# A change to a kernel

A Trainium2 kernel in Tile. Each change is traced through the code before it is run; then its result is given, and at the end why.

## The inputs

From the reference program:

~~~python
D_MODEL = 1024
BATCH = 1
SEQ = 512
DEPTH = 2
D_PLE = 256
D_LRU = 3 * D_MODEL // 4
D_RET = 3 * D_MODEL // 4
D_SGU = D_MODEL // 2
D_MIX = D_LRU + D_RET + D_SGU
LRU_BLOCKS = 8
LRU_BLOCK_DIM = D_LRU // LRU_BLOCKS
CONV_WIDTH = 4
LRU_C = 8.0
RET_HEADS = 6
RET_HEAD_DIM = D_RET // RET_HEADS
RET_CHUNK = 128
ROPE_BASE = 10000.0
SGU_GROUPS = 4
SGU_GROUP_DIM = D_SGU // SGU_GROUPS
SGU_CHUNK = 128
D_IN = 2 * D_LRU + 4 * D_RET + 3 * D_SGU
EPS = 1e-6
_first_inputs = first_inputs
_narrow_inputs = first_inputs
DEPTH_2 = 1
GRID_W = 64
CTX_LEN = 256
HEAD_DIM = 128
N_Q_HEADS = 4
N_KV_HEADS = 2
Q_PER_KV = N_Q_HEADS // N_KV_HEADS
ATTN_WIDTH = N_Q_HEADS * HEAD_DIM
KV_WIDTH = N_KV_HEADS * HEAD_DIM
AXIS_DIM = HEAD_DIM // 2
ROPE_THETA = 10000.0
Q_BLOCK = 128
CONV_WIDTH_2 = D_MODEL - ATTN_WIDTH
CONV_K = 3
MIX_WIDTH = ATTN_WIDTH + CONV_WIDTH_2
Q_END = ATTN_WIDTH
K_END = Q_END + KV_WIDTH
KV_END = K_END + KV_WIDTH
CB_END = KV_END + CONV_WIDTH_2
N_EXPERTS = 32
def setup_inputs(seed=0):
    out = dict(first_inputs(seed))
    for name, value in second_inputs(seed + 1).items():
        if name != "x":
            out[name + "_2"] = value
    return out
def setup_inputs(seed=0):
    import zlib
    import numpy as np
    out = dict(_drawn_inputs(seed))
    spreads = {}
    factors = {'lru_b_a': 4.919,
     'lru_b_x': 2.79,
     'g_norm2_2': 3.917,
     'g_q_2': 2.812,
     'b_router_2': 4.48,
     'b_gate_up_2': 6.141,
     'b_down_2': 22.208}
    for name, (base, spread) in spreads.items():
        noise = np.random.default_rng([zlib.crc32(name.encode()), seed]).standard_normal(out[name].shape)
        drawn = base * np.exp(spread * noise) if base else spread * noise
        out[name] = __import__('jax').numpy.asarray(drawn.astype(out[name].dtype))
    for name, factor in factors.items():
        out[name] = (out[name] * factor).astype(out[name].dtype)
    return out
~~~

## The kernel

This version passes the check below. Parts that the changes do not touch are left out, as marked.

~~~python
import math
from contextlib import ExitStack, contextmanager
import numpy as np
import concourse.bass as bass
import concourse.tile as tile
from concourse import mybir
from concourse._compat import with_exitstack
F32 = mybir.dt.float32
F32R = mybir.dt.float32r
I32 = mybir.dt.int32
U32 = mybir.dt.uint32
AF = mybir.ActivationFunctionType
OP = mybir.AluOpType
PSUM = bass.MemoryType.PSUM
DRAM = bass.MemoryType.DRAM
EPS = 1e-6
T = 512
D = 1024
# ... lines 19 to 28 stand in the diff
def _reg(name, n):
    global _NCOL
    _COLS[name] = (_NCOL, n)
    _NCOL += n
for _l in range(2):
    for _n, _k in (("mix_norm", 8), ("conv_w", 24), ("conv_b", 6), ("b_a", 6), ("b_x", 6),
                   ("ret_norm", 6), ("ple_norm", 8)):
# ... lines 36 to 47 left out
C_XL, C_GL, C_Q, C_K, C_V, C_G, C_U, C_VS, C_GS = 0, 6, 12, 18, 24, 30, 36, 40, 44
C2_Q, C2_K, C2_V, C2_CB, C2_CC, C2_CX = 0, 4, 6, 8, 12, 16
LRU_TILES = [(0, 0), (0, 1), (1, 0), (1, 1), (1, 2), (2, 1), (2, 2)]
HPERM = np.array([a * 64 + h * 32 + j for h in range(2) for a in range(2) for j in range(32)])
# ... lines 52 to 126 left out
    perm = np.concatenate([128 * h + HPERM for h in range(6)])
# ... lines 128 to 158 left out
    rt = np.zeros((128, 128 + 128 + 32 + 4 + 128 + 32), f)
# ... lines 160 to 164 left out
    tok = j + 128 * np.arange(4)[None, :]
# ... lines 166 to 168 left out
class Kern:
    def __init__(self, tc, ctx, d):
        self.tc, self.nc, self.ctx, self.d = tc, tc.nc, ctx, d
        self.const = ctx.enter_context(tc.tile_pool(name="const", bufs=1))
        self.small = ctx.enter_context(tc.tile_pool(name="small", bufs=2))
# ... lines 174 to 183 left out
    def trp(self, name="trp"):
        return self.ps.tile([128, T], F32, name=name, tag="tr", bufs=2)
    def weight_order(self):
        for l in range(2):
            for g in range(2):
                X, G = ([("w1", l, c0 + 3 * g + c) for c in range(3)] for c0 in (C_XL, C_GL))
# ... lines 190 to 221 left out
            hi = self.wsp.tile([128, 1024], F32R, name="wh", tag="wh")
# ... lines 223 to 226 left out
    def weights(self, key, m=128, held=0):
# ... lines 228 to 238 left out
    def split(self, src, hi, lo):
        ins = self.nc.scalar.activation(hi, src, AF.Copy).ins
        self.nc.vector.tensor_sub(lo, src, hi.bitcast(F32))
        return ins
    def rsqrt(self, src, n, scale=None, x=None):
        nc = self.nc
        y = self.small.tile([128, 8], F32, name="ry", tag="ry")[:, :n]
        t = self.small.tile([128, 8], F32, name="rt", tag="rt")[:, :n]
# ... lines 247 to 250 left out
        for _ in range(3):
# ... lines 252 to 262 left out
    def bcast(self, nat, out, nblk=4, p=None):
# ... lines 264 to 269 left out
        for hf in range(2):
# ... lines 271 to 281 left out
        self.ident = c.tile([128, 128], F32, name="ident")
# ... lines 283 to 288 left out
        self.rt = c.tile([128, 452], F32, name="rt")
        self.vals = c.tile([128, 4, 32, 4], F32R, name="vals")
        self.pos = c.tile([128, 4, 32], F32, name="pos")
        self.cmax = c.tile([128, 1], I32, name="cmax")
        self.cnt = c.tile([128, 32], F32, name="cnt")
        self.mod = c.tile([128, 2, 48], F32, name="mod")
# ... lines 295 to 320 left out
        nc.sync.dma_start(pi_, bass.AP(tensor=d["pos"].tensor, offset=d["pos"].offset, ap=[[0, 128], [1, T]]))
# ... lines 322 to 345 left out
    def norm(self, gain, late=False):
# ... lines 347 to 358 left out
        nat = self.small.tile([128, 4], F32, name="nat", tag="nat")
# ... lines 360 to 367 left out
    def square_sum(self, ss, h, k, scale=1.0, n=T):
# ... lines 369 to 377 left out
        steps = iter(between)
# ... lines 379 to 406 left out
        big = lambda dt=F32: self.tl("l", dt, [128, 3, T])
# ... lines 408 to 535 left out
        rows = self.tl("l", shape=[128, 3, T])
# ... lines 537 to 584 left out
    def out_part(self, tiles, mix, per, scale=None, each=None):
        nk = len(mix)
        for t, key in enumerate(tiles):
# ... lines 588 to 605 left out
        y, nat, rs = self.norm(f"mix_norm{l}")
# ... lines 607 to 631 left out
        sg = self.sgu(l, y, rs, nat, filler)
# ... lines 633 to 712 left out
        nc.scalar.activation(yh, t, AF.Identity, bias=b)
# ... lines 714 to 792 left out
        wk = self.context_kv()
# ... lines 794 to 853 left out
    def scores(self, q, kv, P, early=False):
        nc = self.nc
        X = mybir.AxisListType.X
        scale = 128 ** -0.5
        kt = self.kt[kv]
        for b in range(4):
# ... lines 860 to 869 left out
            st = self.small.tile([128, 8], F32, name="ast", tag="ast")
# ... lines 871 to 898 left out
    def router(self):
        nc, tc, d = self.nc, self.tc, self.d
        X = mybir.AxisListType.X
        a2 = self.modcols("a2", "g_norm2", 0, 32)
        rt = self.rt
# ... lines 904 to 918 left out
        shift, scale = ([self.tl(n) for _ in range(2)] for n in "FE")
# ... lines 920 to 931 left out
        for k in range(8):
            h = self.h[k]
            with tc.high_priority(60):
# ... lines 935 to 937 left out
                yh, yl = (self.tl("mix", F32R) for _ in range(2))
                g = a2[:, k:k + 1]
                nc.scalar.activation(yh, h, AF.Copy, scale=g)
                low = nc.vector.scalar_tensor_tensor(yl, h, g, yh.bitcast(F32), op0=OP.mult, op1=OP.subtract).ins
# ... lines 942 to 944 left out
            if k % 2 == 0:
                raw.append(self.wst.tile([128, 4, 256], F32, name="raw", tag="w") if k < 4 else
                           self.tl("v", shape=[128, 4, 256]))
            p = self.acc("hT")
            for b in range(4):
                nc.tensor.transpose(p[:, b * 128:(b + 1) * 128], h[:, b * 128:(b + 1) * 128], self.ident)
            hr = self.hr[:, :, k * 128:(k + 1) * 128]
            nc.scalar.activation(hr, p.rearrange("p (b f) -> p b f", b=4), AF.Copy)
            nc.gpsimd.tensor_mul(raw[-1][:, :, (k % 2) * 128:(k % 2) * 128 + 128], hr,
# ... lines 954 to 960 stand in the diff
        nc.scalar.activation(ls[:32], pl, AF.Copy)
        pt = self.trp("lt")
        for b in range(4):
            nc.tensor.transpose(pt[:, b * 32:(b + 1) * 32], ls[:32, b * 128:(b + 1) * 128], self.ident[:32, :32])
        lg = lgp[:, :, :32]
        B4 = [128, 4, 32]
        mx = self.small.tile([128, 4, 8], F32, name="mx8")
        nc.vector.tensor_mul(lg, pt[:, :128].rearrange("p (b e) -> p b e", b=4), nat[:, :, None].to_broadcast(B4))
        nc.vector.tensor_add(lg, lg, lb[:, None, :].to_broadcast(B4))
# ... lines 970 to 983 left out
        pos = self.pos
# ... lines 985 to 989 left out
        G = self.tl("E")[:, :128].rearrange("p (b e) -> p b e", b=4)
# ... lines 991 to 1016 left out
    def rows_pools(self):
        self.early.close()
        pool = lambda name, bufs: self.tc.tile_pool(name=name, bufs=bufs, reuse_waits="tile")
        self.xgp = self.moe_pools.enter_context(pool("mxg", 2))
        self.wsts = 3 * [self.moe_pools.enter_context(pool("mwa", 3))]
        self.wsts += [self.moe_pools.enter_context(pool("mw", 1))]
        self.hrow = self.moe_pools.enter_context(ExitStack())
        self.hr = self.hrow.enter_context(pool("mhr", 1)).tile([128, 4, D], F32, name="hr")
    def dense(self):
        nc, tc, d = self.nc, self.tc, self.d
        self.hpool = self.ctx.enter_context(tc.tile_pool(name="hp", bufs=8))
        self.moe_pools = ExitStack()
        with ExitStack() as c:
            right = lambda name, bufs=1: c.enter_context(tc.tile_pool(name=name, bufs=bufs, side="right"))
            self.wst = right("wst", 3)
            late = right("late")
# ... lines 1033 to 1056 left out
    def gu(self, name):
        return self.ps.tile([128, T], F32, name=name, tag="gu", bufs=4)
    def dn(self, name):
        return self.ps.tile([128, T], F32, name=name, tag="dn", bufs=2)
    def slot_columns(self, pool, sl, n, tag="", wide=True):
        nc = self.nc
        t = pool.tile([128, n], F32, name="st", tag="st", bufs=2)
        idx = pool.tile([128, n], I32, name="si", tag=f"si{tag}", bufs=2)
        gate = pool.tile([128, n], F32, name="sg", tag=f"sg2{tag}", bufs=2)
        nc.vector.scalar_tensor_tensor(t, sl[:, :, 1], -65536.0, sl[:, :, 0], op0=OP.mult, op1=OP.add)
        nc.vector.tensor_scalar(idx, t, 65536.0, None, op0=OP.add)
        nc.vector.tensor_add(gate, sl[:, :, 2], sl[:, :, 3])
        if wide:
            return idx, gate
        get = pool.tile([128, 1], I32, name="sn", tag="sn", bufs=2)
        put = pool.tile([128, n], I32, name="sp", tag="sp", bufs=2)
        for h in range(2):
            nc.vector.tensor_scalar(get[64 * h:64 * h + 64], t[64 * h:64 * h + 64, h:h + 1], 65536.0, None, op0=OP.add)
        nc.vector.tensor_scalar(put, t, 2.0, self.odd, op0=OP.mult, op1=OP.add)
        return idx, gate, get, put
    def rows(self, idx):
        return bass.IndirectOffsetOnAxis(ap=idx.bitcast(U32), axis=0)
    def accumulate(self, y, idx, h=1):
        self.nc.gpsimd.indirect_dma_start(out=self.x_d.rearrange("t (h c) -> (t h) c", h=h), out_offset=self.rows(idx),
                                          in_=y, in_offset=None, bounds_check=T * h - 1, oob_is_err=False,
                                          compute_op=OP.add)
    def wload(self, src):
        i = self.nw
        self.nw += 1
        w = self.wsts[i % 8].tile([128, 2048], F32, name="w", tag="w", bufs=1 if i % 8 in (3, 7) else 3)
        self.lastw = self.nc.sync.dma_start(w, src).ins
        return w
    def wsplit(self, src):
        i = self.ns
        self.ns += 1
# ... lines 1092 to 1098 stand in the diff
        for _ in range(n):
            key = next(self.wides, None)
            if key:
                self.ready[key] = self.wsplit(self.tile_of(*key))
    def wide_tiles(self):
        late = []
        for r, narrow in ORDER:
            if narrow:
                yield from late
                late = []
            else:
                yield from (("wgu", r, t) for t in range(4))
                yield from late
                yield from (("wgu", r, t) for t in range(4, 8))
                yield from (("wdn", r, t) for t in range(2))
                late = [("wdn", r, t) for t in range(2, 4)]
    def expert_weights(self, *key):
        return self.ready.pop(key) if key in self.ready else self.wload(self.tile_of(*key))
    @contextmanager
    def in_order(self):
        tc = self.tc
        block = tc.nc.cur_bb.bb
        first = block.instructions[-1]
# ... lines 1122 to 1124 left out
        last = {}
        for i in traced[start:]:
            if i.engine in last:
                tc.add_manual_dep(i, last[i.engine], mybir.DependencyInfo(
# ... lines 1129 to 1138 left out
    def behind(self, first):
        with ExitStack() as c:
            for ins in first:
                c.enter_context(self.tc.issue_after(ins))
            yield
    def residual(self):
        nc, wk = self.nc, self.work
        st = wk.tile([128, D], F32, name="bst", tag="ye", bufs=2)
# ... lines 1147 to 1159 left out
        gt = self.work2.tile([128, T], F32R, name="gT", tag="gT")
        p = self.dn("gT")
        for b in range(4):
            nc.tensor.transpose(p[:96, b * 128:(b + 1) * 128], gn[:, b], self.ident)
        nc.scalar.activation(gt[:96], p[:96], AF.Copy)
        for b in range(4):
            rows = slice(b * 128, (b + 1) * 128)
            for h in range(2):
                p = self.dn("xt")
                nc.tensor.matmul(p, gt[:96, rows], gb[h][:96], start=True, stop=True)
                x = self.hr[:, b, h * 512:h * 512 + 512]
                nc.vector.tensor_add(x, x, p)
            nc.gpsimd.dma_start(self.x_d[rows], self.hr[:, b])
        self.hrow.close()
        self.xp = self.moe_pools.enter_context(self.tc.tile_pool(name="mx", bufs=1, reuse_waits="tile"))
# ... lines 1175 to 1206 stand in the diff
        nc.vector.tensor_scalar(adj, self.rank, NW - 0.5, 64.0, op0=OP.is_gt, op1=OP.mult)
        nc.vector.tensor_add(self.cnt, self.cnt, adj)
        cm = wk.tile([128, 1], F32, name="cm")
        nc.vector.reduce_max(cm, self.cnt, axis=X)
        nc.vector.tensor_copy(self.cmax, cm)
        self.tok = wk.tile([128, 4, 2], F32, name="tok")
        nc.vector.tensor_copy(self.tok[:, :, 0], rt[:, 288:292])
        nc.vector.memset(self.tok[:, :, 1], 1.0)
        self.adj = adj
    def narrow_consts(self):
        nc = self.nc
        v = self.vals.bitcast(F32)
        self.pg = self.xp.tile([128, 3, 4, 32], F32, name="pg")
        nc.vector.tensor_copy(self.pg[:, 0], self.pos)
        for c in range(2):
            nc.vector.tensor_copy(self.pg[:, 1 + c], v[:, :, :, 2 + c])
        nc.vector.tensor_add(self.pos, self.pos, self.adj[:, None, :].to_broadcast([128, 4, 32]))
# ... lines 1224 to 1294 stand in the diff
        xg = self.xg.pop(r)
        xs = [], []
        for hf in range(2):
            with self.tc.high_priority(0 if r else AHEAD):
                p = self.trp("xT")
                for k in range(4):
                    c = (4 * hf + k) * 128
                    nc.tensor.transpose(p[:, k * 128:(k + 1) * 128], xg[:, c:c + 128], self.ident)
                p = p.rearrange("p (k s) -> p k s", k=4)
                if narrow:
                    t = self.xp.tile([128, 4, 128], F32, name="xn", tag="xn", bufs=4)
                    nc.scalar.activation(t, p, AF.Copy)
                    for q in range(2):
                        xs[q].extend(t[:, k, 64 * q:64 * q + 64] for k in range(4))
                else:
                    t = [self.hpool.tile([128, 4, 128], F32R, name="x", tag="h", bufs=8) for _ in range(2)]
                    self.split(p, *t)
                    for i in range(2):
                        xs[i].extend(t[i][:, k] for k in range(4))
            yield
        if narrow:
            self.xs[r], self.xs[r + 1] = xs
        else:
            self.xs[r] = xs
    def gate_up(self, r, hf, fill):
        nc = self.nc
        xh, xl = self.xs[r]
        pg, pl = self.gu("pg"), self.gu("pl")
        for t in range(4):
            wh, wl = (w.rearrange("p (k h c) -> p k h c", k=2, h=2) for w in self.expert_weights("wgu", r, 4 * hf + t))
            for s in range(2):
                k = 2 * t + s
                for x, w in ((xh, wh), (xl, wh), (xh, wl)):
                    first = k == 0 and x is xh and w is wh
# ... lines 1329 to 1340 left out
    def activate(self, r, hf, pg, pl):
        nc = self.nc
        sg = self.early.tile([128, T], F32, name="sg", tag="sg")
# ... lines 1344 to 1350 left out
    def narrow_gate_up(self, r, fill):
# ... lines 1352 to 1354 left out
        pg, pl = self.gu("pg"), self.gu("pl")
        for t in range(4):
# ... lines 1357 to 1364 left out
            if t == 3:
                for h, p in enumerate((pg, pl)):
                    for c in range(2):
                        nc.tensor.matmul(p[64 * c:64 * c + 64], self.rsel[:, h, r:r + 1].bitcast(F32).to_broadcast([128, 64]),
                                         self.bias[:, c * 512:c * 512 + 512].bitcast(F32), start=False, stop=True,
                                         skip_group_check=True)
            fill(t)
        self.activate(r, 0, pg, pl)
    def act_rows(self, r, hf, narrow):
        wk = self.work
        act = self.acts.pop((r, hf))
        p = self.trp("aT")
        for k in range(4):
            self.nc.tensor.transpose(p[:, k * 128:(k + 1) * 128], act[:, k * 128:(k + 1) * 128], self.ident)
        p = p.rearrange("p (k s) -> p k s", k=4)
        if narrow:
            a = wk.tile([128, 4, 128], F32, name="an", tag="ah", bufs=2)
            self.nc.scalar.activation(a, p, AF.Copy)
            self.at[r, hf] = a
            return
# ... lines 1385 to 1391 stand in the diff
        ah, al = self.at.pop((r, hf))
        for t in range(2):
            wh, wl = (w.rearrange("p (k c) -> p k c", k=2) for w in self.expert_weights("wdn", r, 2 * hf + t))
            for s in range(2):
                k = 2 * t + s
                for a, w in ((ah, wh), (ah, wl), (al, wh)):
                    for n in range(2):
                        nc.tensor.matmul(self.pd[n], a[:, k], w[:, s, n * 512:(n + 1) * 512],
# ... lines 1400 to 1405 stand in the diff
        for n in range(2):
            c = slice(n * 512, (n + 1) * 512)
            nc.vector.scalar_tensor_tensor(y[:, c], self.pd[n], self.gate[r], self.g2[:, c], op0=OP.mult, op1=OP.mult)
        self.accumulate(y, self.idx[r])
    def narrow_down(self, r):
        nc, wk = self.nc, self.work
        pd = self.dn("pd")
        a = self.at.pop((r, 0))
        for t in range(4):
            w = self.expert_weights("wdn", r, t).rearrange("p (k c) -> p k c", k=2)
            for s in range(2):
                k = 2 * t + s
                for n in range(2):
                    nc.tensor.matmul(pd[64 * n:64 * n + 64], a[:, k % 4, k // 4 * 64:k // 4 * 64 + 64],
# ... lines 1420 to 1459 stand in the diff
                    if h == 0:
                        nc.gpsimd.tensor_mul(x, x, gf[:, hi])
            with self.tc.high_priority(AHEAD):
                nc.vector.tensor_add(ms[:, 0], ms[:, 0], ms[:, 1])
                r = self.rsqrt(ms[:, 0], 2, 1.0 / D)
            for i in range(2):
                for h in range(2):
                    b = 2 * g + i
                    x, rb = self.xr[h][b], r[:, i:i + 1]
                    if h == 0:
                        nc.scalar.activation(x, x, AF.Copy, scale=rb)
                    else:
                        nc.vector.scalar_tensor_tensor(x, x, rb, gf[:, 512:], op0=OP.mult, op1=OP.mult)
                    nc.sync.dma_start(self.out[b * 128:(b + 1) * 128, halves[h][0]], x)
    def gate_rows(self, g2):
        self.row_bcast(self.mod[:, 0, 40:48], [g2[:, h * 512:(h + 1) * 512] for h in range(2)])
    def expert_consts(self):
        nc = self.nc
        self.sig7 = self.work2.tile([128, 1], F32, name="sig7", bufs=1)
        nc.vector.memset(self.sig7, 7.0)
        nc.scalar.activation(self.sig7, self.sig7, AF.Sigmoid, scale=1.702)
        self.g2 = self.work2.tile([128, D], F32, name="g2")
        self.gate_rows(self.g2)
    def expert_bias(self, pool):
        nc, d = self.nc, self.d
        self.bias = pool.tile([128, 1024], F32R, name="bias")
        self.sel = self.const.tile([128, 2, 32], F32R, name="sel")
        nc.gpsimd.memset(self.sel.bitcast(F32), 0.0)
        st = self.wsts[3].tile([128, 2048], F32, name="bst", tag="w", bufs=1)[:, :1024]
        one = self.one = self.const.tile([128, 1], F32, name="one")
        for h in range(2):
            nc.vector.memset(one[64 * h:64 * h + 64], float(h))
            for r in (64 * h, 64 * h + 32):
# ... lines 1493 to 1501 stand in the diff
            pool = lambda name, bufs=1: c.enter_context(tc.tile_pool(name=name, bufs=bufs, side="right",
                                                                     reuse_waits="tile"))
            late = pool("mlate")
            self.work = late
            self.early = pool("mearly", 2)
            self.work2 = pool("mwork")
            first = pool("mwfirst")
            self.whs = [first, self.early, self.early]
# ... lines 1510 to 1552 stand in the diff
                    self.narrow_gate_up(r, lambda t: fill(t, 0))
                    act = r, 0, 1
                else:
                    self.gate_up(r, 0, lambda t: fill(t, 0))
                if down:
                    down[0](*down[1:])
                if not narrow:
# ... lines 1560 to 1566 stand in the diff
            self.act_rows(*act)
            down[0](*down[1:])
    def overflow(self, out):
        nc, tc, d = self.nc, self.tc, self.d
        pos_d = nc.dram_tensor("pos_rows", [32, 128, 4], F32, kind="Internal").ap()
        val_d = nc.dram_tensor("val_rows", [32, 128, 16], F32, kind="Internal").ap()
        n = nc.values_load(self.cmax[0:1, 0:1], min_val=0, max_val=T)
        with tc.If(n > CAP):
            with ExitStack() as c:
                wk = c.enter_context(tc.tile_pool(name="ow", bufs=1))
# ... lines 1577 to 1579 left out
                nc.vector.tensor_copy(pe, self.pos.rearrange("p b e -> p e b"))
                ve = wk.tile([128, 32, 4, 4], F32, name="ve")
                nc.vector.tensor_copy(ve, self.vals.bitcast(F32).rearrange("p b e c -> p e b c"))
                nc.sync.dma_start(pos_d.rearrange("e p b -> p e b"), pe)
                nc.sync.dma_start(val_d.rearrange("e p c -> p e c"), ve.rearrange("p e b c -> p e (b c)"))
                with tc.For_i(0, 32) as e:
                    one = bass.ds(e, 1)
# ... lines 1587 to 1590 left out
                    def rows(name, src, m):
                        return load(name, [128, m], src[one].to_broadcast([128, m]))
# ... lines 1593 to 1595 left out
                    gu = [load(f"gu{t}", [128, 2048], d["wgu"][one, t].rearrange("e p c -> (e p) c")) for t in range(8)]
                    dn = [load(f"dn{t}", [128, 2048], d["wdn"][one, t].rearrange("e p c -> (e p) c")) for t in range(4)]
                    gu = [w.rearrange("p (k h c) -> p k h c", k=2, h=2) for w in gu]
                    dn = [w.rearrange("p (k c) -> p k c", k=2) for w in dn]
                    for j in range(4):
# ... lines 1601 to 1604 left out
                        for b in range(4):
                            oh = wk.tile([128, 128], F32, name="ooh", tag="ooh")
                            nc.vector.tensor_scalar(oh, self.rt[:, 128:256], pj[:, b:b + 1], None, op0=OP.is_equal)
                            nc.tensor.matmul(ps[:, :4], oh, va[:, 4 * b:4 * b + 4], start=b == 0, stop=b == 3)
                        sl = wk.tile([128, 1, 4], F32, name="osl", tag="osl")
                        nc.vector.tensor_copy(sl[:, 0], ps[:, :4])
                        idx, gate = self.slot_columns(wk, sl, 1)
                        xg = wk.tile([128, D], F32, name="oxg", tag="oxg")
                        nc.gpsimd.memset(xg, 0.0)
                        nc.gpsimd.indirect_dma_start(
                            out=xg, out_offset=None, in_=self.h_d[:, :],
                            in_offset=self.rows(idx),
                            bounds_check=T - 1, oob_is_err=False)
                        xT = wk.tile([128, 8, 128], F32, name="oxT", tag="oxT")
# ... lines 1619 to 1628 left out
                        for hf in range(2):
# ... lines 1630 to 1638 left out
                            sg = wk.tile([128, 512], F32, name="osg", tag="osg")
# ... lines 1640 to 1656 left out
    def final(self, out):
        nc, tc, d = self.nc, self.tc, self.d
        with ExitStack() as c:
            wk = c.enter_context(tc.tile_pool(name="fin", bufs=2))
            gf = wk.tile([128, D], F32, name="gf", bufs=1)
            nc.sync.dma_start(gf, bass.AP(tensor=d["gfin"].tensor, offset=d["gfin"].offset, ap=[[0, 128], [1, D]]))
            for b in range(4):
                x = wk.tile([128, D], F32, name="fx", bufs=4)
# ... lines 1665 to 1674 left out
    k.x_d = tc.nc.dram_tensor("x_rows", [T, D], F32, kind="Internal").ap()
    k.h_d = tc.nc.dram_tensor("h_rows", [T, D], F32, kind="Internal").ap()
# ... lines 1677 to 1698 left out
~~~

## The check

Each version is built for the chip and then run in the instruction-level simulator with its race detector on. The run must end, and the outputs must be finite and agree with the reference within bounds. A version can fail by a data race, a semaphore race, a deadlock, NaN or inf, wrong values, a read of memory that it has not written, or a refusal by the build. The simulator fills memory that was never written with NaN and refuses most reads of bytes that still belong to an earlier tile. Tile gives a tile its slot at its first write; tiles of one tag take their slots in the order in which the code first writes them, while other ready work may be reordered; a deadlock over slots is found when the kernel is built. The race detector takes semaphore waits and drains, with what follows from them, as order. Queue order serves between TensorE's matmuls and transposes, except in the row-tile case below; on another engine it does not order a compute instruction's write after an earlier compute instruction's read, whatever the distance. It also counts as data races, when nothing orders them, two engines on one PSUM bank and 32-partition quadrant, reads included; two matmuls from different row tiles of one tiling mode into one bank and quadrant; and two Pool instructions in which different Q7 cores both read or both write the same 16 partitions, the cores being counted from each operand's start partition. A wait on an engine's compute instruction covers its earlier compute instructions. Most reads of SBUF or PSUM bytes last written under another tensor's name are refused, padding included.

## Change 1, to the kernel above

~~~diff
--- before.py
+++ after.py
@@ -19,10 +19,10 @@
 DC = 8
 CAP = 128
 NW = 16
-ORDER = [(0, 0), (1, 0), (2, 0)]
-for _r in range(3, NW):
-    ORDER += [(_r + NW - 3, 1), (_r, 0)]
-ORDER += [(_r, 1) for _r in range(2 * NW - 3, 32)]
+ORDER = [(0, 0), (1, 0)]
+for _r in range(2, NW):
+    ORDER += [(_r + NW - 2, 1), (_r, 0)]
+ORDER += [(_r, 1) for _r in range(2 * NW - 2, 32)]
 AHEAD = 300
 _COLS = {}
 _NCOL = 0
@@ -954,7 +954,8 @@
                                  scale[k // 4][:, None, (k % 4) * 128:(k % 4) * 128 + 128].to_broadcast([128, 4, 128]))
             if k < 7:
                 yield
-        nat = self.small.tile([128, 4], F32, name="nat2")
+        nat = self.nat = self.small.tile([128, 4], F32, name="nat2", bufs=1)
+        self.a2 = a2
         with tc.issue_after(low):
             nc.vector.tensor_copy(nat, self.rsqrt(self.colsum(ss, sq), 4, 1.0 / D))
         ls = self.tl("C")
@@ -1092,7 +1093,7 @@
         w = self.wload(src)
         hi = self.whs[i % 3].tile([128, 2048], F32R, name="wh", tag="wh", bufs=2 if i % 3 else 1)
         lo = self.wls[i % 3].tile([128, 2048], F32R, name="wl", tag="wl", bufs=2 if i % 3 else 1)
-        with self.behind(self.last if i == 0 else self.urgent if i < 8 else ()):
+        with self.behind((self.hot,) if i == 0 else self.urgent if i < 8 else ()):
             self.split(w, hi, lo)
         return hi, lo
     def split_next(self, n=1):
@@ -1175,32 +1176,32 @@
     def ranks(self):
         nc, rt, wk = self.nc, self.rt, self.work2
         X = mybir.AxisListType.X
-        S = [128, 32, 32]
         iota = rt[:, 256:288]
-        key = wk.tile([128, 32], F32, name="key")
-        nc.vector.tensor_add(key, self.cnt, rt[:, 420:452])
-        big = wk.tile(S, F32, name="big", tag="oh")
-        nc.vector.tensor_tensor(big, key[:, None, :].to_broadcast(S), key[:, :, None].to_broadcast(S), op=OP.is_gt)
-        rank = wk.tile([128, 4, 32], F32, name="rank")
-        nc.vector.reduce_sum(rank[:, 0], big, axis=X)
-        nc.vector.tensor_copy(rank[:, 1:], rank[:, 0:1].to_broadcast([128, 3, 32]))
-        self.rank = rank[:, 0]
-        big = wk.tile(S, F32, name="big", tag="oh")
-        nc.vector.tensor_tensor(big, self.rank[:, None, :].to_broadcast(S), iota[:, :, None].to_broadcast(S),
-                                op=OP.is_equal)
-        nc.vector.tensor_mul(big, big, iota[:, None, :].to_broadcast(S))
-        nc.vector.reduce_sum(key, big, axis=X)
-        self.perm = wk.tile([128, 32], I32, name="perm")
-        nc.vector.tensor_copy(self.perm, key)
-        p = self.trp("rc")
-        nc.tensor.transpose(p[:, :128], rank.rearrange("p a e -> p (a e)"), self.ident)
-        rc = wk.tile([128, 3], F32, name="rc")
-        nc.vector.tensor_copy(rc[:, 0:1], p[:, 0:1])
+        S = [128, 4, 32]
+        buf = wk.tile([128, 256], F32, name="key", tag="slr", bufs=1)
+        key = buf[:, :128].rearrange("p (a e) -> p a e", a=4)
+        nc.vector.tensor_tensor(key, self.cnt[:, None, :].to_broadcast(S), rt[:, None, 420:452].to_broadcast(S), op=OP.add)
+        p = self.trp("kc")
+        nc.tensor.transpose(p[:, :128], key.rearrange("p a e -> p (a e)"), self.ident)
+        rc = wk.tile([128, 4], F32, name="rc")
+        nc.vector.tensor_copy(rc[:, 3:4], p[:, 0:1])
+        more = buf[:, 128:160]
+        nc.vector.tensor_scalar(more, key[:, 0], rc[:, 3:4], None, op0=OP.is_gt)
+        nc.vector.reduce_sum(rc[:, 0:1], more, axis=X)
+        p = self.trp("rk")
+        nc.tensor.transpose(p[:, :128], rc[:, 0:1].to_broadcast([128, 128]), self.ident)
+        self.rank = wk.tile([128, 32], F32, name="rank")
+        nc.vector.tensor_copy(self.rank, p[:, :32])
         nc.vector.tensor_copy(rc[:, 2:3], self.one)
         nc.vector.tensor_scalar(rc[:, 1:2], self.one, -1.0, 1.0, op0=OP.mult, op1=OP.add)
         self.rsel = wk.tile([128, 2, 32], F32R, name="rsel")
         for h in range(2):
             nc.vector.tensor_scalar(self.rsel[:, h], iota, rc[:, 0:1], rc[:, 1 + h:2 + h], op0=OP.is_equal, op1=OP.mult)
+        p = self.trp("perm")
+        nc.tensor.matmul(p[:, :32], rt[:32, 288:289].to_broadcast([32, 128]), self.rsel[:32, 0].bitcast(F32),
+                         start=True, stop=True)
+        self.perm = wk.tile([128, 32], I32, name="perm")
+        nc.vector.tensor_copy(self.perm, p[:, :32])
         self.odd = wk.tile([128, 1], F32, name="odd")
         nc.vector.tensor_scalar(self.odd, self.one, 131072.0, None, op0=OP.add)
         adj = wk.tile([128, 32], F32, name="adj")
@@ -1224,71 +1225,102 @@
         self.g2n = self.xp.tile([128, T], F32, name="g2n")
         for h in range(2):
             nc.vector.tensor_copy(self.g2n[64 * h:64 * h + 64], self.g2[64 * h:64 * h + 64, h * 512:h * 512 + 512])
+    def first_slots(self):
+        self.hots = self.xgp.tile([128, D], F32, name="hots", tag="xg").rearrange("p (q b s) -> p q b s", q=2, b=4)
+        with self.tc.high_priority(AHEAD):
+            for q in range(2):
+                for b in range(4):
+                    hot = self.nc.vector.tensor_scalar(self.hots[:, q, b], self.rt[:, 292:420], self.pos[:, b, q:q + 1],
+                                                       self.nat[:, b:b + 1], op0=OP.is_equal, op1=OP.mult).ins
+                    if q == 0:
+                        self.hot = hot
+    def first_inputs(self, q):
+        nc = self.nc
+        xs = [], []
+        for hf in range(2):
+            with self.tc.high_priority(0 if q else AHEAD):
+                p = self.trp("xT")
+                t = self.early.tile([128, 4, 128], F32, name="x0", tag="sg")
+                for k in range(4):
+                    c = 4 * hf + k
+                    pk = p[:, k * 128:(k + 1) * 128]
+                    for b in range(4):
+                        nc.tensor.matmul(pk, self.hr[:, b, c * 128:(c + 1) * 128], self.hots[:, q, b],
+                                         start=b == 0, stop=b == 3)
+                    g, o = self.a2[:, c:c + 1], self.mod[:, 0, 24 + c:25 + c]
+                    if k % 2:
+                        nc.vector.tensor_scalar(t[:, k], pk, g, o, op0=OP.mult, op1=OP.add)
+                    else:
+                        nc.scalar.activation(t[:, k], pk, AF.Identity, scale=g, bias=o)
+                x = [self.hpool.tile([128, 4, 128], F32R, name="x", tag="h", bufs=8) for _ in range(2)]
+                self.split(t, *x)
+                for i in range(2):
+                    xs[i].extend(x[i][:, k] for k in range(4))
+            yield
+        self.xs[q] = xs
     def slots(self, r, narrow):
-        nc, tc, wk = self.nc, self.tc, self.work2
-        with tc.high_priority(0 if r else AHEAD):
-            if r == 0:
-                pos = self.pos.rearrange("p b e -> p e b")[:, 0:2]
-                vals = self.vals[:, :, 0:2]
+        nc, wk = self.nc, self.work2
+        if r == 0:
+            pos = self.pos.rearrange("p b e -> p e b")[:, 0:2]
+            vals = self.vals[:, :, 0:2]
+        else:
+            S = [128, 2, 12, 32]
+            m = wk.tile([128, 2, 32], F32, name="rm", tag="rm", bufs=1)
+            nc.vector.tensor_tensor(m, self.rank[:, None, :].to_broadcast([128, 2, 32]),
+                                    self.rt[:, 256 + r:258 + r, None].to_broadcast([128, 2, 32]), op=OP.is_equal)
+            t = wk.tile([128, 1024], F32, name="pick", tag="oh")[:, :768].rearrange("p (q j e) -> p q j e", q=2, j=12)
+            nc.vector.tensor_mul(t, self.pg.rearrange("p c b e -> p (c b) e")[:, None].to_broadcast(S),
+                                 m[:, :, None, :].to_broadcast(S))
+            at = wk.tile([128, 2, 12], F32, name="picked", tag="picked", bufs=1)
+            nc.vector.reduce_sum(at, t, axis=mybir.AxisListType.X)
+            vals = wk.tile([128, 4, 2, 4], F32R, name="rvals", tag="rvals", bufs=1)
+            nc.vector.tensor_copy(vals[:, :, :, 0:2], self.tok[:, :, None, :].to_broadcast([128, 4, 2, 2]))
+            for q in range(2):
+                nc.vector.tensor_copy(vals[:, :, q, 2:4], at[:, q, 4:].rearrange("p (c b) -> p b c", c=2))
+            pos = at[:, :, 0:4]
+        oh = wk.tile([128, 2, 4, 128], F32R, name="oh", tag="oh")
+        if narrow:
+            S = [128, 2, 4, 64]
+            for h in range(2):
+                nc.vector.tensor_tensor(oh[:, :, :, 64 * h:64 * h + 64],
+                                        self.rt[:, None, None, 128:192].to_broadcast(S),
+                                        pos[:, :, :, None].to_broadcast(S), op=OP.is_equal)
+        else:
+            S = [128, 2, 4, 128]
+            nc.vector.tensor_tensor(oh, self.rt[:, None, None, 292:420].to_broadcast(S),
+                                    pos[:, :, :, None].to_broadcast(S), op=OP.is_equal)
+        yield
+        yield
+        p = self.trp("slot")
+        for b in range(4):
+            nc.tensor.matmul(p[:8, :256].rearrange("p (q s) -> p q s", q=2),
+                             vals[:, b].rearrange("p e c -> p (e c)"), oh[:, :, b], start=b == 0, stop=b == 3)
+        st = wk.tile([128, 256], F32, name="slr", tag="slr", bufs=1)
+        nc.scalar.activation(st[:8], p[:8, :256], AF.Copy)
+        yield
+        p = self.trp("slotT")
+        for q in range(2):
+            nc.tensor.transpose(p[:, q * 8:q * 8 + 8], st[:8, q * 128:(q + 1) * 128], self.ident[:8, :8])
+        sl = wk.tile([128, 2, 4], F32, name="slc", tag="slc", bufs=2)
+        for q in range(2):
+            nc.vector.tensor_copy(sl[:, q], p[:, 12 * q:12 * q + 4])
+        idx, gate, *more = self.slot_columns(wk, sl, 2, "n" * narrow, not narrow)
+        for q in range(2):
+            self.gate[r + q] = gate[:, q:q + 1]
+            self.idx[r + q] = idx[:, q:q + 1]
+            if narrow:
+                self.put[r + q] = more[1][:, q:q + 1]
+        for q in range(1 if narrow else 2 if r else 0):
+            if narrow:
+                x = self.xp.tile([128, D], F32, name="xgn", tag="xgn", bufs=1)
             else:
-                S = [128, 2, 12, 32]
-                m = wk.tile([128, 2, 32], F32, name="rm", tag="rm", bufs=1)
-                nc.vector.tensor_tensor(m, self.rank[:, None, :].to_broadcast([128, 2, 32]),
-                                        self.rt[:, 256 + r:258 + r, None].to_broadcast([128, 2, 32]), op=OP.is_equal)
-                t = wk.tile([128, 1024], F32, name="pick", tag="oh")[:, :768].rearrange("p (q j e) -> p q j e", q=2, j=12)
-                nc.vector.tensor_mul(t, self.pg.rearrange("p c b e -> p (c b) e")[:, None].to_broadcast(S),
-                                     m[:, :, None, :].to_broadcast(S))
-                at = wk.tile([128, 2, 12], F32, name="picked", tag="picked", bufs=1)
-                nc.vector.reduce_sum(at, t, axis=mybir.AxisListType.X)
-                vals = wk.tile([128, 4, 2, 4], F32R, name="rvals", tag="rvals", bufs=1)
-                nc.vector.tensor_copy(vals[:, :, :, 0:2], self.tok[:, :, None, :].to_broadcast([128, 4, 2, 2]))
-                for q in range(2):
-                    nc.vector.tensor_copy(vals[:, :, q, 2:4], at[:, q, 4:].rearrange("p (c b) -> p b c", c=2))
-                pos = at[:, :, 0:4]
-            oh = wk.tile([128, 2, 4, 128], F32R, name="oh", tag="oh")
-            if narrow:
-                S = [128, 2, 4, 64]
-                for h in range(2):
-                    nc.vector.tensor_tensor(oh[:, :, :, 64 * h:64 * h + 64],
-                                            self.rt[:, None, None, 128:192].to_broadcast(S),
-                                            pos[:, :, :, None].to_broadcast(S), op=OP.is_equal)
-            else:
-                S = [128, 2, 4, 128]
-                hot = nc.vector.tensor_tensor(oh, self.rt[:, None, None, 292:420].to_broadcast(S),
-                                              pos[:, :, :, None].to_broadcast(S), op=OP.is_equal).ins
-                if r == 0:
-                    self.hot = hot
-        yield
-        with tc.high_priority(0 if r else AHEAD):
-            p = self.trp("slot")
-            for b in range(4):
-                nc.tensor.matmul(p[:8, :256].rearrange("p (q s) -> p q s", q=2),
-                                 vals[:, b].rearrange("p e c -> p (e c)"), oh[:, :, b], start=b == 0, stop=b == 3)
-            st = wk.tile([128, 256], F32, name="slr", tag="slr", bufs=1)
-            nc.scalar.activation(st[:8], p[:8, :256], AF.Copy)
-            p = self.trp("slotT")
-            for q in range(2):
-                nc.tensor.transpose(p[:, q * 8:q * 8 + 8], st[:8, q * 128:(q + 1) * 128], self.ident[:8, :8])
-            sl = wk.tile([128, 2, 4], F32, name="slc", tag="slc", bufs=2)
-            for q in range(2):
-                nc.vector.tensor_copy(sl[:, q], p[:, 12 * q:12 * q + 4])
-            idx, gate, *more = self.slot_columns(wk, sl, 2, "n" * narrow, not narrow)
-            for q in range(2):
-                self.gate[r + q] = gate[:, q:q + 1]
-                self.idx[r + q] = idx[:, q:q + 1]
-                if narrow:
-                    self.put[r + q] = more[1][:, q:q + 1]
-            for q in range(1 if narrow else 2):
-                if narrow:
-                    x = self.xp.tile([128, D], F32, name="xgn", tag="xgn", bufs=1)
-                else:
-                    x = self.xgp.tile([128, D], F32, name="xg", tag="xg")
-                if r in (0, NW):
-                    nc.gpsimd.memset(x, 0.0)
-                nc.gpsimd.indirect_dma_start(out=x, out_offset=None, in_=self.h_d[:, :],
-                                             in_offset=self.rows(more[0] if narrow else self.idx[r + q]),
-                                             bounds_check=T - 1, oob_is_err=False)
-                self.xg[r + q] = x
+                x = self.xgp.tile([128, D], F32, name="xg", tag="xg")
+            if r in (2, NW):
+                nc.gpsimd.memset(x, 0.0)
+            nc.gpsimd.indirect_dma_start(out=x, out_offset=None, in_=self.h_d[:, :],
+                                         in_offset=self.rows(more[0] if narrow else self.idx[r + q]),
+                                         bounds_check=T - 1, oob_is_err=False)
+            self.xg[r + q] = x
         yield
     def inputs(self, r, narrow):
         nc = self.nc
@@ -1385,7 +1417,7 @@
         ah, al = (wk.tile([128, 4, 128], F32R, name=f"a{x}", tag=f"a{x}", bufs=2) for x in "hl")
         self.split(p, ah, al)
         self.at[r, hf] = ah, al
-    def down(self, r, hf):
+    def down(self, r, hf, fill=None):
         nc, wk = self.nc, self.work
         if hf == 0:
             self.pd = [self.dn("pd") for _ in range(2)]
@@ -1400,6 +1432,8 @@
                                          start=hf == 0 and k == 0 and a is ah and w is wh,
                                          stop=hf == 1 and k == 3 and a is al)
             self.split_next()
+            if fill:
+                fill(t)
         if hf == 0:
             return
         y = wk.tile([128, D], F32, name="ye", tag="ye", bufs=2)
@@ -1420,40 +1454,56 @@
                                      w[:, s, n * 512:(n + 1) * 512], start=k == 0, stop=k == 7, skip_group_check=True)
         y = wk.tile([128, D], F32, name="ye", tag="ye", bufs=2)[:, :512]
         nc.vector.scalar_tensor_tensor(y, pd, self.gate[r], self.g2n, op0=OP.mult, op1=OP.mult)
+        if (r, 1) in ORDER[-2:]:
+            ys = (self.xp.tile([128, D], F32R, name="ys", tag="xgn", bufs=1) if (r, 1) == ORDER[-2] else
+                  self.whs[0].tile([128, 2048], F32R, name="ys", tag="wh", bufs=1)[:, :D])
+            if (r, 1) == ORDER[-1]:
+                self.finish_first()
+            self.split(y, ys[:, :512], ys[:, 512:])
+            self.ys.append(ys)
         if (r, 1) == ORDER[-1]:
-            self.finish(y)
+            self.finish()
         self.accumulate(y, self.put[r], 2)
     def last_rows(self):
-        nc = self.nc
+        nc, d = self.nc, self.d
+        self.ys, self.fx = [], {}
         self.xr = [[self.hpool.tile([128, T], F32, name="xr", tag="h") for _ in range(4)] for _ in range(2)]
-        tok = self.small.tile([128, 1], F32, name="ltok")
-        nc.vector.tensor_copy(tok, self.idx[ORDER[-1][0]])
-        self.to = self.work2.tile([128, T], F32R, name="to", tag="gT")
+        self.gf = self.xgp.tile([128, D], F32, name="gf", tag="xg")
+        nc.gpsimd.dma_start(self.gf, bass.AP(tensor=d["gfin"].tensor, offset=d["gfin"].offset, ap=[[0, 128], [1, D]]))
+        tok = self.small.tile([128, 2], F32, name="ltok")
+        self.to = self.xgp.tile([128, 2, T], F32R, name="to", tag="xg")
+        for i in range(2):
+            nc.vector.tensor_copy(tok[:, i:i + 1], self.idx[ORDER[i - 2][0]])
+            for b in range(4):
+                nc.vector.tensor_scalar(self.to[:, i, b * 128:(b + 1) * 128], self.rt[:, 128:256], 128.0 * b,
+                                        tok[:, i:i + 1], op0=OP.add, op1=OP.is_equal)
         for b in range(4):
-            nc.vector.tensor_scalar(self.to[:, b * 128:(b + 1) * 128], self.rt[:, 128:256], 128.0 * b, tok,
-                                    op0=OP.add, op1=OP.is_equal)
-    def finish(self, y):
-        nc, d = self.nc, self.d
-        gf = self.wsts[7].tile([128, 2048], F32, name="gf", tag="w", bufs=1)[:, :D]
-        nc.sync.dma_start(gf, bass.AP(tensor=d["gfin"].tensor, offset=d["gfin"].offset, ap=[[0, 128], [1, D]]))
-        ys = self.whs[0].tile([128, 2048], F32R, name="ys", tag="wh", bufs=1)
+            for h in range(2):
+                nc.gpsimd.dma_start(self.xr[h][b], self.x_d[b * 128:(b + 1) * 128, h * 512:h * 512 + 512])
+    def finish_part(self, g, i):
+        for h in range(2):
+            rows = slice(64 * h, 64 * h + 64)
+            for b in (2 * g, 2 * g + 1):
+                if i == 0:
+                    self.fx[h, b] = self.gu("fx") if g == 0 else self.trp("fx") if h == 0 else self.dn("fx")
+                for x in range(2):
+                    self.nc.tensor.matmul(self.fx[h, b], self.to[rows, i, b * 128:(b + 1) * 128],
+                                          self.ys[i][rows, x * 512:x * 512 + 512], start=i + x == 0, stop=i + x == 2)
+    def finish_first(self):
+        self.finish_part(0, 0)
+    def finish(self):
+        nc, d, gf = self.nc, self.d, self.gf
         sq = self.early.tile([128, T], F32, name="fsq", tag="sg")
         halves = [(slice(h * 512, h * 512 + 512), slice(D + h * 512, D + h * 512 + 512)) for h in range(2)]
-        for b in range(4):
-            for h in range(2):
-                with self.tc.issue_after(self.lastw):
-                    nc.sync.dma_start(self.xr[h][b], self.x_d[b * 128:(b + 1) * 128, halves[h][0]])
-        self.split(y, ys[:, :512], ys[:, 512:1024])
+        self.finish_part(0, 1)
+        self.finish_part(1, 0)
+        self.finish_part(1, 1)
         for g in range(2):
             ms = self.small.tile([128, 2, 2], F32, name="fms")
             for h, (hi, lo) in enumerate(halves):
                 for i in range(2):
                     b = 2 * g + i
-                    p = self.gu("fx") if g == 0 else self.trp("fx") if h == 0 else self.dn("fx")
-                    rows = slice(64 * h, 64 * h + 64)
-                    to = self.to[rows, b * 128:(b + 1) * 128]
-                    nc.tensor.matmul(p, to, ys[rows, :512], start=True, stop=False)
-                    nc.tensor.matmul(p, to, ys[rows, 512:1024], start=False, stop=True)
+                    p = self.fx[h, b]
                     x = self.xr[h][b]
                     nc.vector.tensor_add(x, x, p)
                     nc.scalar.activation(sq, x, AF.Square, accum_out=ms[:, h, i:i + 1])
@@ -1493,9 +1543,10 @@
                 nc.sync.dma_start(st[r:r + 32], d["bgu"][:, h * 1024:(h + 1) * 1024])
                 nc.vector.tensor_copy(self.sel[r:r + 32, h], self.ident[r:r + 32, r:r + 32])
         nc.scalar.activation(self.bias, st, AF.Identity, bias=one)
-        for r in (32, 96):
-            nc.vector.scalar_tensor_tensor(self.bias[r:r + 32], st[r:r + 32], one[r:r + 32],
-                                           self.bias[r:r + 32].bitcast(F32), op0=OP.add, op1=OP.subtract)
+        with self.tc.issue_after(self.hot):
+            for r in (32, 96):
+                nc.vector.scalar_tensor_tensor(self.bias[r:r + 32], st[r:r + 32], one[r:r + 32],
+                                               self.bias[r:r + 32].bitcast(F32), op0=OP.add, op1=OP.subtract)
     def moe(self):
         tc = self.tc
         with self.moe_pools as c:
@@ -1510,43 +1561,60 @@
             self.wls = [first, self.work2, self.work2]
             self.wsts += 3 * [pool("mw3", 3)] + [late]
             self.nw, self.ns, self.xp = 0, 0, None
+            self.first_slots()
             self.expert_bias(first)
             self.xs, self.acts, self.idx, self.gate, self.put, self.xg, self.at, self.expert = ({} for _ in range(8))
             self.wides, self.ready = self.wide_tiles(), {}
-            todo = [[] for _ in ORDER]
+            slots, inputs = ([[] for _ in ORDER] for _ in range(2))
             wide = [p for p, x in enumerate(ORDER) if not x[1]]
             before = lambda p: max((q for q in wide if q <= p), default=0)
             for p, (r, narrow) in enumerate(ORDER):
-                if p and (not narrow or (r - NW) % 2 == 0):
-                    todo[before(p - 1)].append((self.inputs, r, narrow))
-            for p, (r, narrow) in enumerate(ORDER):
-                if r and (r - NW * narrow) % 2 == 0:
-                    todo[max(before(p - 3), narrow)].append((self.slots, r, narrow))
-            for _ in self.slots(0, 0):
+                if r > 1 and (not narrow or (r - NW) % 2 == 0):
+                    inputs[before(p - 1)].append((r, narrow))
+                if r > 1 and (r - NW * narrow) % 2 == 0:
+                    slots[max(before(p - 3 - 2 * (narrow and p > 6)), 1 - narrow)].append((r, narrow))
+            for _ in self.first_inputs(0):
                 pass
-            for _ in self.inputs(0, 0):
-                pass
-            self.last, self.urgent = self.urgent, (self.hot, self.scaled)
+            self.urgent = self.hot, self.scaled
             act = down = None
             self.split_next(3)
             ordered = c.enter_context(ExitStack())
             for p, (r, narrow) in enumerate(ORDER):
                 if p == 1:
                     ordered.enter_context(self.in_order())
-                steps = (x for f, *a in todo[p] for x in f(*a))
+                def work():
+                    if p == 0:
+                        yield
+                        yield from self.first_inputs(1)
+                        self.ranks()
+                        yield
+                        yield
+                        yield from self.slots(0, 0)
+                    late = [x for x in inputs[p] if any(y[0] <= x[0] < y[0] + 2 for y in slots[p])]
+                    first = [x for x in inputs[p] if x not in late]
+                    new = [self.slots(*x) for x in slots[p]]
+                    for n, g in enumerate(new or [iter(())]):
+                        if next(g, None) is None:
+                            yield
+                        while first:
+                            yield from self.inputs(*first.pop(0))
+                        yield from g
+                    for x in late:
+                        for _ in range(2):
+                            yield
+                        yield from self.inputs(*x)
+                steps = work() if not narrow else iter(())
                 def fill(t, hf):
-                    if t == (-1 if narrow and not ORDER[p - 1][1] else 1) and act:
+                    if t == (-1 if narrow and not ORDER[p - 1][1] else 1) and hf < 2 and act:
                         self.act_rows(*act)
-                    if t > 0 and p + hf or t == 3:
-                        next(steps, None)
-                    if p == 0 and (t, hf) == (0, 1):
+                    if t == 0 and hf == 0 and p == 0:
+                        with self.behind(self.urgent):
+                            self.expert_consts()
+                    if t == 0 and hf == 1 and p == 0:
                         with self.behind(self.urgent):
                             self.residual()
                             self.narrow_consts()
-                    if t == 0 and p + hf == 0:
-                        with self.behind(self.urgent):
-                            self.expert_consts()
-                            self.ranks()
+                    next(steps, None)
                 if p == 31:
                     self.last_rows()
                 if narrow:
@@ -1560,7 +1628,7 @@
                     act = r, 0, 0
                     self.gate_up(r, 1, lambda t: fill(t, 1))
                     act = r, 1, 0
-                    self.down(r, 0)
+                    self.down(r, 0, lambda t: fill(t, 2))
                 for _ in steps:
                     pass
                 down = (self.narrow_down, r) if narrow else (self.down, r, 1)
~~~

### Trace

1. The hunks, in order.
- `ORDER`: wide 0, 1, then (r+14, 1), (r, 0) for r = 2..15, then narrow 30, 31.
- router: `nat2` gets bufs=1 and is kept; `a2` is kept.
- `wsplit`: split 0 goes behind `self.hot`.
- `ranks`: transposes replace the 32x32 compares; tags slr and tr.
- `first_slots`, `first_inputs`: x for experts 0 and 1 by matmul from `hr`; tags xg, sg, h, tr.
- `slots`: more yields; r=0 no longer gathers.
- `down`: takes `fill`.
- tail: `ys`, `fx`, `to`, `gf`; tags xgn, wh, xg, gu, tr, dn.
- `expert_bias`: issue_after hot.
- `moe`: new schedule of slots and inputs.

2. ORDER by hand: p=0 (0,0), 1 (1,0), 2 (16,1), 3 (2,0), 4 (17,1), 5 (3,0), ..., 28 (29,1), 29 (15,0), 30 (30,1), 31 (31,1). That is 2+28+2 = 32 entries, each r once. `wide` = 0, 1, 3, 5, ..., 29.

3. Is the rank still right? `kc` column 0 puts key[e] at partition 32a+e; `more` is key[p, e'] > rc3[p]; its sum is the number of larger keys, as before. `rk` transposes a broadcast column, so p[i, j] = rc0[j], and `p[:, :32]` is the rank row on every partition. `perm` sums rt[e, 288]·rsel[e, 0, j] over e < 32; `tok = j + 128 * np.arange(4)` gives rt[e, 288] = e, and rc1 = 1 - one = 1 on partitions 0..63. So perm[j] is the expert of rank j. Both matmul operands are F32. All 128 columns of key, and every `rc` column, are written before they are read. Closed.

4. Is `adj` written before `narrow_consts` reads it? Fill calls at p=0: (0,0) expert_consts, then the first yield; (1,0) `first_inputs(1)` half 0; (2,0) half 1; (3,0) `ranks()`; (0,1) residual and narrow_consts, then a yield; (1,1) onward `slots(0,0)`. `ranks` comes one fill before `self.adj` is used. `g2` comes from expert_consts, four fills earlier.

5. `slots(0,0)` now reads `pos` after `pos += adj`. Does that shift experts 0 and 1? adj is 64 only for rank > 15.5. The ranked pairs start at r=2 while pair 0 takes experts 0 and 1 by number, so the scheme needs those two at ranks 0 and 1; the tie column rt[420:452] that would fix this is not printed. The old code needs the same rank assignment to handle every expert once, so adj is 0 there.

6. `first_inputs` arithmetic: lhsT `hr[:, b, c*128...]` is tokens by features, rhs `hots[:, q, b]` tokens by slots with value nat. The sum over b gives h·nat by slot, then ·a2 + mod[24+c]. Columns 32 are the scale for a2 and 40:48 the gate, so 24 is the shift. Empty slots get the shift alone, and their idx is out of bounds in `accumulate`. `hr` is changed in place by `residual`, which is traced after both first_inputs calls; the in-place add is a tracked WAR.

7. Bank use there: four groups k share one bank of `p`. Each is finished before the next start=True clears the bits; the Trainium skill (PSUM) says data is not cleared, only bits. ScalarE and VectorE read pk alternately while TensorE goes on to the next k in that bank. That would collide, but Tile orders same-bank accesses of two engines within one tensor, reads included.

8. Are `a2` and `nat` alive? `nat` is in `self.small`, a pool of the kernel context, with one slot. `modcols`, which makes a2, is not printed; no printed line puts it in a closed pool. `self.scaled` is set in unprinted code too; no removed line sets it.

9. `hots` takes xg slot 0; x2 takes slot 1, x3 slot 0 after first_inputs(1). `r in (2, NW)` memsets both before the gather, so no NaN remains. The h tag: xs[0] 4 + xs[1] 4 = 8 tiles; inputs(2) at p=1 reuses those of xs[0], whose reads ended in p=0.

10. Slot schedule: slots[0]=(16,1); slots[1]=(2,0); slots[3]=(18,1),(4,0); slots[5]=(20,1); slots[7]=(6,0); slots[9]=(22,1); slots[25]=(30,1). inputs[1]=(16),(2); [3]=(3); [5]=(18),(4); [7]=(5); [9]=(20),(6); [29]=(30). Pair 16 runs after narrow_consts in p=0, so `pg`, `odd` and `xp` exist.

11. Could a single-buffer tile deadlock under `in_order`? xgn: at p=5 slots(20) runs its first part, then inputs(18) and inputs(4), and only then the gather; inputs(18) has read the old xgn. At p=3 inputs(16) is past. The xg tag at p=7: inputs(5) precedes the gathers of 6 and 7.

12. The `sg2n` tag has two slots: 16 A, 18 B, 20 A, 22 B. gate[17] is last read by narrow_down(17), called in p=5 between the two gate_up halves. Is gate(20) written first? Fills: (0,0) first part; (1,0),(2,0) inputs 18; (3,0) inputs 4 half 0; then narrow_down(17); (0,1) inputs 4 half 1; (1,1) empty step; (2,1) matmul; (3,1) slot_columns. The write follows the read by a whole half. p=9 (pair 22 over 18/19) and p=13 (24 over 20/21) have the same two inputs in front, as does p=25. The wide tag: slots(4) at p=3 over gate 0/1, last read by down(1,1) in p=2. Closed.

13. Wide weights: per wide entry 8 + 4 takes, and `wide_tiles` yields in the order of use for two wides in a row as for three. The fill inside `down` uses tr only, so both held dn slots are not asked for.

14. Tail: `last_rows` at p=31 is traced after down(15,1) and before narrow_down(30). xr therefore lacks exactly experts 30 and 31, and `finish_part` adds i=0 (30) and i=1 (31) with idx[30], idx[31]. The later `accumulate` calls write x_d after those reads, a tracked WAR on the same DRAM tensor.

15. `fx`: start at i+x=0, stop at 2. g=0 takes four gu slots, g=1 two tr and two dn, one bank each; the pd, pg and pl there were read earlier. Each bank gets rows of one h only, so no bank sees two row tiles. ys[0] sits in xgn after inputs(30); ys[1] in `wh`, as the old ys did. `finish_first` needs ys[0] only.

16. The gf and to tiles take xg slots whose last readers were inputs(14) and inputs(15), at p=25 and p=27; gf is 4 KiB, to 2·512·4 = 4 KiB, both fitting. The tok scalar is F32. No pool grows: rank and the compare buffers shrink.

17. Weighing: no step ended in a failure. The riskiest new access is the early narrow `slot_columns` over a live gate, closed by `while first: yield from self.inputs(...)` before `yield from g`, which places it after narrow_down. The remaining doubt is the unprinted lifetime of a2 and the tie column. The forecast is that it passes.

Verdict before the run: it passes the check (chance of passing: 77 in 100).

### Result

The version passed the check. It also gave the right result on a Trainium2 chip.

## Why change 1 passed

A near version deadlocked:

~~~text
DeadlockException: Deadlock detected!
Tile pick_11950 (needed by I-11951, InstTensorTensor from kernel.py::1272) is waiting for a slot of tag 'oh' of pool 'mwork' (bufs=1); all of that tag's slots are held by oh_11945.
Tile w_12116 (needed by I-12117, InstDMACopy from kernel.py::1088) is waiting for a slot of tag 'w' (without tag= or offset=, a tile's tag is its name) of pool 'mw3' (bufs=3); all of that tag's slots are held by w_11972, w_12006, w_12041.
If the tiles on a line above must be live at the same time, raise bufs= for their tag or give some of them another tag.
  line 1765, in kernel: with tile.TileContext(nc) as tc:
~~~

From that version to this one:

~~~diff
--- before.py
+++ after.py
@@ -1573,5 +1573,5 @@
                     inputs[before(p - 1)].append((r, narrow))
                 if r > 1 and (r - NW * narrow) % 2 == 0:
-                    slots[max(before(p - 3), 1 - narrow)].append((r, narrow))
+                    slots[max(before(p - 3 - 2 * (narrow and p > 6)), 1 - narrow)].append((r, narrow))
             for _ in self.first_inputs(0):
                 pass
@@ -1591,14 +1591,12 @@
                         yield
                         yield from self.slots(0, 0)
+                    late = [x for x in inputs[p] if any(y[0] <= x[0] < y[0] + 2 for y in slots[p])]
+                    first = [x for x in inputs[p] if x not in late]
                     new = [self.slots(*x) for x in slots[p]]
-                    for g in new:
-                        next(g)
-                    if new:
-                        yield
-                    late = [x for x in inputs[p] if any(y[0] <= x[0] < y[0] + 2 for y in slots[p])]
-                    for x in inputs[p]:
-                        if x not in late:
-                            yield from self.inputs(*x)
-                    for g in new:
+                    for n, g in enumerate(new or [iter(())]):
+                        if next(g, None) is None:
+                            yield
+                        while first:
+                            yield from self.inputs(*first.pop(0))
                         yield from g
                     for x in late:
~~~

The easiest place to break is tag `oh`, one slot in pool `mwork` by the message. Each ranked `slots` generator first writes `pick` and then `oh` in that tag; `oh` is read only by the slot matmuls two yields later. At p=3 two generators run, (18,1) and (4,0).

The near version advanced both at once: `for g in new:` / `next(g)`. So `pick` of pair 4 was traced behind `oh` of pair 18 and before the matmuls that free it. With `in_order` entered at p=1, the matmuls could not move in front. The message says the same: a `pick` tile waits for tag 'oh', held by `oh_11945`. That this is p=3 is likely; the message does not give the pair. The `w` line on 'mw3' is likely a consequence in the ordered chain.

This version steps one generator, then runs `yield from g` to its end before the next starts. At p=3 the matmuls of pair 18 fall in fill (0,1) and `pick` of pair 4 in (2,1), so the slot is free. The rule, that tiles of one tag take slots in order of first write and a build-time cycle is refused, comes from the check's text and the message.

The trace in hindsight. The forecast was right, but the danger that the near version met was not tested. Step 11 asks "Could a single-buffer tile deadlock" and takes only xgn and xg; tag `oh`, shared by two generators at p=3, is left out, though step 10 lists both in slots[3]. Step 12's fill count at p=5 recounts correctly, but slots[5] holds one generator, so it says nothing of the order of two.

Step 16's "the compare buffers shrink" is true of the buffers but frees nothing in their tag: `big` was 32·32 = 1024 floats in tag `oh`, and the `oh` tile is 2·4·128 = 1024, so that tag keeps 4096 bytes.

Steps 5 and 8 rested on left-out lines (the tie column, `modcols`); the pass settles both for the check's inputs.

To carry over. When a change interleaves generators that share a one-slot tag under a forced issue order, list every tile of that tag and check that the last read of one is traced before the first write of the next.
